# A change to a kernel

A Trainium2 kernel in raw Bass. Each change is traced through the code before it is run; then its result is given, and at the end why.

## The inputs

From the reference program:

~~~python
D_MODEL = 1024
BATCH = 1
SEQ = 2048
DEPTH = 1
DEC_BATCH = 8
DEC_SEQ = 4
PAST_LEN = 2048
PAGE_SIZE = 128
W_GROUP = D_MODEL // 4
D_MIX = 4 * W_GROUP
N_HEADS = 4
HEAD_DIM = W_GROUP // N_HEADS
N_IN_COLS = 9 * W_GROUP
CONV_A = 4
CONV_B = 3
RGLRU_C = 8.0
POOL_WINDOWS = (2, 4, 8, 16)
POOL_BUF = max(POOL_WINDOWS) - 1
POOL_GROUP = W_GROUP // len(POOL_WINDOWS)
D_FF = 4 * D_MODEL
Q_BLOCK = 128
SB_BIAS_INIT = -7.0
ALPHA = (2.0 * DEPTH) ** 0.25
BETA = (8.0 * DEPTH) ** -0.25
LN_EPS = 1e-5
kernel_name = "hybrid_parallel_heads_decode_step"
~~~

The reference program's inputs, by name, type and shape:

~~~text
x_prompt: float32 [1, 2048, 1024]
x_sample: float32 [8, 4, 1024]
cache_k: float32 [1, 160, 128, 4, 64]
cache_v: float32 [1, 160, 128, 4, 64]
state_rglru_h: float32 [1, 8, 256]
state_conv_a: float32 [1, 8, 3, 256]
state_conv_b: float32 [1, 8, 2, 256]
state_pool: float32 [1, 8, 15, 256]
page_table: int32 [8, 16]
ln_in_g: float32 [1024]
ln_in_b: float32 [1024]
w_in: float32 [1, 1024, 2304]
conv_a_w: float32 [1, 4, 256]
conv_a_b: float32 [1, 256]
lru_wa: float32 [1, 4, 64, 64]
lru_ba: float32 [1, 256]
lru_wx: float32 [1, 4, 64, 64]
lru_bx: float32 [1, 256]
lru_lambda: float32 [1, 256]
conv_b_w: float32 [1, 3, 256]
sb_bias: float32 [1, 4]
pool_w: float32 [1, 4, 64, 64]
pool_scale: float32 [1, 256]
w_out: float32 [1, 1024, 1024]
ln1_g: float32 [1, 1024]
ln1_b: float32 [1, 1024]
w_ff1: float32 [1, 1024, 4096]
w_ff2: float32 [1, 4096, 1024]
ln2_g: float32 [1, 1024]
ln2_b: float32 [1, 1024]
~~~

## The kernel

This version passes the check below. Parts that the changes do not touch are left out, as marked.

~~~python
from contextlib import ExitStack, contextmanager
import numpy as np
import concourse.bass as bass
from concourse import mybir
F32 = mybir.dt.float32
F32R = mybir.dt.float32r
I32 = mybir.dt.int32
ACT = mybir.ActivationFunctionType
ALU = mybir.AluOpType
P = 128
D = 1024
KT = D // P
# ... lines 13 to 16 left out
BLK = 416
NB = TOK // BLK
ROW = 104
NR = BLK // ROW
NC_IN = 18
# ... lines 22 to 50 left out
XA, GA, XB, GB, GC, Q, K, V, XP = range(9)
ORDER = [(g, c) for g in (XA, GA, XB, GC, GB, XP, K, V, Q) for c in (0, 1)]
AT = {gc: n for n, gc in enumerate(ORDER)}
K0 = AT[K, 0]
# ... lines 55 to 61 left out
    a = SEQ + halo
    return tile[:, a:a + DECB * (halo + DECT)].rearrange("p (b t) -> p b t", b=DECB)
def new_of(tile):
    return tile[:, SEQ:TOK].rearrange("p (b t) -> p b t", b=DECB)
def ext_at(tile, halo):
    a = LASTW + halo
    return tile[:, a:a + DECB * (halo + DECT)].rearrange("p (b t) -> p b t", b=DECB)
def tile_of(t, k):
    return t[:, bass.ds(k, 1), :].rearrange("p o t -> p (o t)")
# ... lines 71 to 81 stand in the diff
    if r < 56:
        return "up", b, 3, r - 48
    if b < NB - 1 and r < 64:
        return "out", b + 1, 0, r - 56
    return "down", b, 3, r % 8
def tile_at(n):
# ... lines 88 to 93 stand in the diff
    p = 2 * i + q % 2
    if q < 2:
# ... lines 96 to 102 stand in the diff
FIRST = [SETS.index((c, h, c)) for c in range(CH) for h in range(NH)]
FINAL = [SETS.index((c, h, 0)) for c in range(CH) for h in range(NH)]
ALONE = 20
SLOTS = N_UNITS + 4
SHARE = (50, 50, SLOTS - ALONE - 100)
SLOT_AT = {}
for _b, _n in enumerate(SHARE):
    for _j in range(_n):
        SLOT_AT[base_of(_b) + 8 + _j] = ALONE + sum(SHARE[:_b]) + _j
ROWS2 = (1, 2, 4, 6)
KORD = (0, 1, 2, 3, 6, 7, 4, 5)
NEED = (4, 8, 12, 16, 16)
GRP = 4
# ... lines 116 to 136 stand in the diff
LASTW = SEQ - (NB - 1) * BLK
SUNITS = 2 * 4 * DECB
K_AT, V_AT = 10, 33
# ... lines 140 to 150 stand in the diff
def v_made(h, a):
    return 2 * a + h // 2
def v_tiles_done(tau):
    return len(V_AT_STEP) + len([t for t in V_AT_SLOT if t < tau])
TOPS = [t for t in range(N_UNITS) if SETS[t // 4][0] == SETS[t // 4][2]]
def unit(t):
    v, i = divmod(t, 4)
    c, h, a = SETS[v]
    return v, i, CHW if a < c else (i + 1) * P, a == c
def build(nc, x_all, w_all, pvec, lnp, rows2, gates_a, gates_x, poolw, sbh, sbr, masks, ident_d, ck, cv, ptab,
          st_h, st_a, st_b, st_p, y_out, kv_out, so_out):
    ctx = ExitStack()
    with ctx:
        def sb(name, shape, dt=F32, stack=ctx):
            return stack.enter_context(nc.sbuf_tensor(name, shape, dt))
        def sem(name):
            return ctx.enter_context(nc.semaphore(name))
        proj_d = nc.dram_tensor("proj_scratch", (NC_IN, P, TOK), F32, kind="Internal").ap()
        x1_d = nc.dram_tensor("x1_scratch", (KT, P, TOK), F32, kind="Internal").ap()
        vt_d = nc.dram_tensor("v_scratch", (CH, 2, P, 2, 4 * P), F32, kind="Internal").ap()
        y_d = nc.dram_tensor("mixed_scratch", (KT, P, TOK), F32, kind="Internal").ap()
        PS = ctx.enter_context(nc.psum_tensor("PS", [P, 8, 512], F32))
        ident = sb("ident", [P, P])
# ... lines 174 to 185 left out
        std = sb("std", [P, 4])
# ... lines 187 to 192 left out
        with ExitStack() as e1:
            xlate = sb("x_late", [P, NB - 2, 2, KT, BLK], F32R, e1)
            stage = sb("stage", [P, STG, BLK], F32, e1)
# ... lines 196 to 227 left out
        def x_hi(b):
            return xearly[:, b, 0, :, :] if b < 2 else xlate[:, b - 2, 0, :, :]
        def x_lo(b):
            return xearly[:, b, 1, :, :] if b < 2 else xlate[:, b - 2, 1, :, :]
# ... lines 232 to 236 left out
        def wp_hi(p):
            if p >= NC_IN:
                return w_hi(p - NC_IN)
            return wh[:, p_slot(p), :] if p_slot(p) < 2 else whp[p_slot(p) - 2][:, :]
        def wp_lo(p):
            if p >= NC_IN:
                return w_lo(p - NC_IN)
            return wl[:, p_slot(p), :] if p_slot(p) < 2 else wlp[p_slot(p) - 2][:, :]
        with ExitStack() as e:
            ah = sb("a_hi", [P, KT, BLK], F32R, e)
            al = sb("a_lo", [P, KT, BLK], F32R, e)
            xr = sb("x_residual", [P, KT, BLK], F32, e)
# ... lines 249 to 251 left out
            hf = sb("h_full", [P, 2, BLK], F32, e)
# ... lines 253 to 304 left out
        s_root = sem("root_tried")
# ... lines 306 to 308 left out
        s_pst, s_ev1 = sem("proj_step_done"), sem("proj_evacuated")
# ... lines 310 to 341 left out
        s_ylow, s_yc, s_yc_st = sem("y_low_made"), sem("y_head_made"), sem("y_head_stored")
        s_yin, s_yin2, s_x1in = sem("y_in"), sem("y_attention_in"), sem("x1_in")
        s_afree = sem("a_pair_used")
        s_yh, s_yl = sem("y_hi_made"), sem("y_lo_made")
        s_step, s_oev, s_ft = sem("step_done"), sem("outproj_evacuated"), sem("forward_transposed")
        s_r, s_hf, s_hh, s_hl = sem("relu_made"), sem("h_full_made"), sem("h_hi_made"), sem("h_lo_made")
        s_fev = sem("mlp_evacuated")
        s_xfa, s_xfd = sem("x_full_even_made"), sem("x_full_odd_made")
        s_row, s_out, s_so = sem("row_scaled"), sem("y_stored"), sem("state_stored")
# ... lines 351 to 356 stand in the diff
                for n in (2, 3):
                    eng.wait_ge(s_t1st[n], 16 * (NB - 1))
            if b == NB - 1 and i >= 2:
                eng.wait_ge(s_t1st[i - 2], 16 * NB)
                eng.wait_ge(other, b * KT + k - 3)
            elif b:
                eng.wait_ge(s_t1st[i], 16 * b)
                eng.wait_ge(other, (b - 1) * KT + k + 1)
        def wait_apart(eng, sem, value):
            eng.wait_ge(sem, value)
            eng.nop(nofuse=True)
# ... lines 368 to 399 left out
        def _(sp):
# ... lines 401 to 404 left out
            def load_raw(p):
                if p >= 2:
                    sp.wait_ge(s_wl, p - 1)
                sp.dma_start(raw[:, p % 2, :], w_all[AT[PORD[p]] if p < NC_IN else p]).then_inc(s_raw[p % 2], 16)
# ... lines 409 to 418 left out
            def store_stage(j):
                p, b = P_STEPS[j]
                g, c = PORD[p]
                dst = kv_out[2 * (g == V) + c] if g in (K, V) else proj_d[AT[g, c]]
                sp.wait_ge(s_ev1, j + 1)
                sp.dma_start(dst[:, b * BLK:(b + 1) * BLK], stage[:, j % STG, :]).then_inc(s_stg[j % STG], 16)
            load_rows(0)
            const(ident[:, :], ident_d)
# ... lines 427 to 464 left out
            def load_weights(n):
                sp.wait_ge(s_wl, n + (NC_IN - 1))
                sp.dma_start(raw[:, n % 2, :], w_all[tile_at(n)]).then_inc(s_raw[n % 2], 16)
            def stored(g, half, c):
                if c < 2:
                    for d in range(c * CHW // BLK, (c * CHW + CHW - 1) // BLK + 1):
                        j = P_AT[P_OF[g, half], d]
                        sp.wait_ge(s_stg[j % STG], 16 * (j // STG + 1))
            def load_q(w):
                c, h = divmod(w, NH)
                stored(Q, h // 2, c)
                rows = proj_d[AT[Q, h // 2], HD * (h % 2):HD * (h % 2) + HD, c * CHW:(c + 1) * CHW]
# ... lines 477 to 480 left out
            def load_k(v):
                c, h, a = SETS[v]
                stored(K, h // 2, a)
                rows = kv_out[h // 2, HD * (h % 2):HD * (h % 2) + HD, a * CHW:(a + 1) * CHW]
                if v:
                    sp.wait_ge(s_klo, v)
                for half in range(2):
                    sp.dma_start(kst[HD * half:HD * half + HD, :], rows).then_inc(s_kin2, 16)
            def load_v_rows(m):
                a, pair = divmod(m, 2)
# ... lines 491 to 496 stand in the diff
                sp.wait_ge(s_vlo, m + 1)
                tile = vmk[:, :, :, :].rearrange("p h j c -> p (h j c)").bitcast(F32)
                sp.dma_start(vt_d[m // 2, m % 2].rearrange("p h c -> p (h c)"), tile).then_inc(s_vts, 16)
            def load_v(v):
                c, h, a = SETS[v]
                sp.wait_ge(s_vts, 16 * (v_made(h, a) + 1))
                if v:
                    sp.wait_ge(s_av, v)
                sp.dma_start(vhl[:, :, :].rearrange("p j c -> p (j c)").bitcast(F32), vt_d[a, h // 2, :, h % 2]).then_inc(s_vin3, 16)
            def attention(tau):
# ... lines 507 to 516 left out
                if tau % 4 == 3 and (tau - 7) // 4 in FINAL:
                    w = FINAL.index((tau - 7) // 4)
                    c, h = divmod(w, NH)
# ... lines 520 to 523 left out
            def load_x1(b):
                if b:
                    sp.wait_ge(s_fev, (b - 1) * FT + KT)
                sp.dma_start(xr[:, :, :], x1_d[:, :, cols(b)].rearrange("k p t -> p k t")).then_inc(s_x1in, 16)
# ... lines 528 to 545 left out
            def sample_inputs():
                sp.wait_ge(s_yc_st, 16 * CH * NH)
                sp.wait_ge(s_pt, 16)
                for c in range(2):
                    for n, src in enumerate((proj_d[AT[Q, c]], kv_out[c], kv_out[2 + c])):
                        sp.dma_start(kqs[:, 2 * n + c, :], src[:, SEQ:TOK]).then_inc(s_kqs, 16)
            def sample_pages(u):
                if u == 0:
                    sp.wait_ge(s_bt, NB * KT + 4 * KT)
# ... lines 555 to 561 stand in the diff
                    for tau in p_taus(j, half):
                        if tau:
                            attention(tau)
                if j in V_AT_STEP:
                    store_v_tile(V_AT_STEP[j])
                store_stage(j)
                if j + 2 in V_AT_STEP:
# ... lines 569 to 575 stand in the diff
                    load_k(0)
                    load_y(0)
                if j == FIN_AT + 15:
                    load_x1(0)
            for u in range(STG):
                sp.wait_ge(s_stg[u], STORES[u])
            for m in s_t1st:
                sp.wait_ge(m, 16 * NB)
            sp.wait_ge(s_so, 16)
            load_y_attention(0)
# ... lines 586 to 592 stand in the diff
                            sample_pages(u)
                    for u in range(RING, SUNITS, 2):
                        if r == (K_AT + (u - RING) // 2 if u < 32 + RING else V_AT + (u - 36) // 2):
                            sample_pages(u)
                if n + 4 < N_STEPS:
# ... lines 598 to 604 stand in the diff
                if b < NB - 1:
                    if r == (20 if b < 3 else 28):
                        load_x1(b + 1)
                    if r == (40 if b < 3 else 50):
                        load_y(b + 1)
                    if r == 52:
                        load_y_attention(b + 1)
                if b == 3:
# ... lines 613 to 625 left out
        def _(pe):
            def turn_back(b, k):
# ... lines 628 to 632 left out
                for j in range(NR):
                    ins = pe.transpose(PS[:, 4 + k % 4, j * ROW:(j + 1) * ROW], x_rows(b)[0:ROW, j, k * P:(k + 1) * P],
                                       ident[0:ROW, 0:ROW])
                ins.then_inc(s_bt, 1)
            def project(j, amid=(), turned=()):
                p, b = P_STEPS[j]
                pe.wait_ge(s_wl, p + 1)
                if j >= 3:
                    pe.wait_ge(s_ev1, j - 2)
                out = PS[:, j % 3, 0:BLK]
                for k in range(KT):
# ... lines 644 to 651 left out
                    pe.matmul(out, w_h, x_hi(b)[:, k, :], start=(k == 0), stop=False)
                    pe.matmul(out, w_h, x_lo(b)[:, k, :], start=False, stop=False)
                    ins = pe.matmul(out, w_l, x_hi(b)[:, k, :], start=False, stop=(k == KT - 1))
                ins.then_inc(s_pst, 1)
# ... lines 656 to 690 left out
            def turn(t):
# ... lines 692 to 695 left out
                for j in range(w // P):
                    ins = pe.transpose(PS[:, 5 + 2 * (t % 2), j * P:(j + 1) * P], sP[:, t % 3, j * P:(j + 1) * P], ident[:, :])
                ins.then_inc(s_tr, 1)
            def turn_v(m):
# ... lines 700 to 702 left out
                for j in range(4):
                    ins = pe.transpose(PS[:, 4, j * P:(j + 1) * P], vmk[:, 0, j, :].bitcast(F32), ident[:, :])
# ... lines 705 to 731 left out
            def sample_new():
                pe.wait_ge(s_kqs, 96)
                for hp in range(2):
                    ins = pe.transpose(PS[0:SMP, 4, hp * P:(hp + 1) * P], kqs[:, 4 + hp, :], ident[:, :])
# ... lines 736 to 738 left out
                pe.wait_ge(s_yc, CH * NH)
# ... lines 740 to 746 left out
            def sample_turn(u):
# ... lines 748 to 752 left out
                for hp in range(2):
                    for g in range(4):
                        ins = pe.transpose(PS[:, 4 + 2 * (u % 2) + hp, g * P:(g + 1) * P],
                                           pg[:, u % RING, g * 2 * P + hp * P:g * 2 * P + (hp + 1) * P], ident[:, :])
# ... lines 757 to 767 left out
            def sample_w_turn(k):
# ... lines 769 to 773 left out
                if k == 0:
                    pe.transpose(PS[0:SMP, 5, 0:P], sS[:, PAST:PAST + SMP], ident[:, :])
                for j in range(4):
                    t = 4 * (3 - k) + j
                    ins = pe.transpose(PS[:, 4 + 2 * (k % 2), j * P:(j + 1) * P], sS[:, t * P:(t + 1) * P], ident[:, :])
                ins.then_inc(s_wsT, 1)
            def sample_values(m):
                b, c = divmod(m, 4)
# ... lines 782 to 814 left out
                    sample_w_turn(r - (K_AT + 19))
                m = 2 * (r - 1 - V_AT) + half
                if 0 <= m < 32:
                    sample_values(m)
                if half == 1 and r - V_AT >= 3 and (r - V_AT - 3) % 2 == 0 and (r - V_AT - 3) // 2 < DECB:
                    sample_pairs((r - V_AT - 3) // 2)
            def free_bank(n):
                kind, b, q, i = step_at(n)
                if kind == "up":
# ... lines 824 to 829 stand in the diff
                kind, b, q, i = step_at(n)
                if 0 in groups:
# ... lines 832 to 844 stand in the diff
                        elif kind == "up" and q == 0:
                            pe.wait_ge(s_xl, (NB + b) * KT + k + 1)
                        elif kind == "out" and g % 2 == 0:
                            pe.wait_ge(s_yl, b * 4 + g // 2 + 1)
                    w_h, w_l = w_hi(n)[:, k * P:(k + 1) * P], w_lo(n)[:, k * P:(k + 1) * P]
                    pe.matmul(out, w_h, mh_[:, k, :], start=(g == 0), stop=False)
                    pe.matmul(out, w_h, ml_[:, k, :], start=False, stop=False)
                    ins = pe.matmul(out, w_l, mh_[:, k, :], start=False, stop=(g == KT - 1))
                    if kind == "up" and q == 3 and i == KT - 1 and b < NB - 1 and g in (1, 3, 5):
                        ins.then_inc(s_afree, 1)
                if KT - 1 in groups:
                    ins.then_inc(s_step, 1)
            def forward(src, e, j, lnb):
                for k in range(KT):
                    bank = 4 + 2 * (j % 2) + k // 4
                    ins = pe.transpose(PS[0:ROW, bank, (k % 4) * P:(k % 4 + 1) * P], src[:, k, j * ROW:(j + 1) * ROW], ident[:, :])
                ins.then_inc(s_ft, 1)
            def first_half(src):
                for j in range(NR):
                    for k in range(4):
                        ins = pe.transpose(PS[0:ROW, 4 + j, k * P:(k + 1) * P], src[:, k, j * ROW:(j + 1) * ROW], ident[:, :])
                    ins.then_inc(s_fh, 1)
            def second_half(src, done):
                for j in range(NR):
                    pe.wait_ge(s_fc, done + j + 1)
                    for k in range(4):
                        ins = pe.transpose(PS[0:ROW, 4 + j, k * P:(k + 1) * P], src[:, 4 + k, j * ROW:(j + 1) * ROW], ident[:, :])
                    ins.then_inc(s_ft, 1)
            def norm1_row(b, j):
                if j == 0:
                    pe.wait_ge(s_oev, (b + 1) * KT)
# ... lines 876 to 879 left out
                forward(xr, 0, j, 0)
            def norm1_back(b, ks):
                for k in ks:
                    if b == 0 and k < 4:
                        pe.wait_ge(s_natd, NR)
                        pe.wait_ge(s_nat, NATB + k + 1)
                    if b and k == 0:
                        pe.wait_ge(s_nat, NATB + b * NR + NR)
                    if k >= 4:
                        pe.wait_ge(s_xfd if k % 2 else s_xfa, XFB + b * 4 + (k - 4) // 2 + 1)
                    for j in range(NR):
                        ins = pe.transpose(PS[:, 4 + k % 4, j * ROW:(j + 1) * ROW], nat3[0:ROW, j, k * P:(k + 1) * P],
                                           ident[0:ROW, 0:ROW])
                    ins.then_inc(s_bt, 1)
            def norm2_row(b, j):
                if j == 0:
                    pe.wait_ge(s_fev, (b + 1) * FT)
                if j >= 2:
                    pe.wait_ge(s_row, b * NR + j - 1)
                forward(acc, 0, j, 0)
            pe.wait_ge(s_const, CONST_ALL)
            for j in range(NB * GRP, N_P):
                if j - 1 in A_AT:
# ... lines 903 to 909 stand in the diff
                    turn_v(V_AT_STEP[j])
# ... lines 911 to 927 stand in the diff
                if b >= 0:
                    if b < NB - 1 and r in (65, 67):
                        if r == 65 and b < len(SHARE):
                            attention_paused(ALONE + sum(SHARE[:b + 1]))
                        norm1_row(b + 1, r - 65)
                        norm1_row(b + 1, r - 64)
                    if b < NB - 1 and r in (69, 70, 71):
                        norm1_back(b + 1, (2 * r - 138, 2 * r - 137))
                    if b >= 1 and r == 0:
                        norm1_back(b, (6, 7))
# ... lines 938 to 949 left out
                elif n > 1:
                    dense(n)
            pe.wait_ge(s_fev, NB * FT)
            second_half(acc, NR)
        @block.scalar
        def _(act):
            own = Tally(act, s_act)
            def split_hi(p):
# ... lines 958 to 964 stand in the diff
                act.activation(dst, src, ACT.Identity, bias=nmr[0:ROW, col:col + 1], scale=rstd[0:ROW, col:col + 1]).then_inc(s_nat, 1)
            def block_std(b):
                act.wait_ge(s_ve, b + 1)
                act.activation(std[0:ROW, :], var[0:ROW, :], ACT.Sqrt).then_inc(s_std, 1)
            def block_norm(b):
                act.wait_ge(s_nmr, b + 1)
                for j in (0, 2):
                    row = x_rows(b)[0:ROW, j, :]
                    act.activation(row, row, ACT.Identity, bias=nmr[0:ROW, j:j + 1], scale=rstd[0:ROW, j:j + 1]).then_inc(s_nat, 2)
            def block_back(b, ks):
                for k in ks:
# ... lines 976 to 983 left out
                    act.activation(x_hi(b)[:, k, :], x_full(b, k), ACT.Copy).then_inc(s_xh, 1)
            def put_out(j):
                act.wait_ge(s_pst, j + 1)
                if j >= STG:
                    act.wait_ge(s_stg[j % STG], 16 * (j // STG))
                act.activation(stage[:, j % STG, :], PS[:, j % 3, 0:BLK], ACT.Copy).then_inc(s_ev1, 1)
            act.wait_ge(s_mzero, 1)
            act.activation(std[0:ROW, :], gsel[0:ROW, 0, 0, 0:NR], ACT.Sqrt).then_inc(s_root, 1)
            wait_apart(act, s_root, 1)
# ... lines 993 to 1017 left out
            def a_act(n):
                c, b = divmod(n, NB)
# ... lines 1020 to 1028 left out
                act.activation(aq[:, :], ar[:, :], ACT.Sqrt)
                act.wait_ge(s_ain[n % 2], A_IN[n])
                act.activation(ag[:, n % 2, :], ag[:, n % 2, :], ACT.Gelu_apprx_tanh).then_inc(s_aact, 1)
            def d_act(n):
# ... lines 1033 to 1035 left out
                act.activation(d6[:, :], PS[:, 5, 0:BLK], ACT.Copy, bias=0.0, scale=pv[:, n // NB, PSC:PSC + 1]).then_inc(s_dev, 1)
            def round_q(w):
# ... lines 1038 to 1040 left out
                act.activation(qs[:, w % 2, :], qst[:, :], ACT.Copy).then_inc(s_qhi, 1)
            def round_k(v):
                act.wait_ge(s_kin2, 32 * (v + 1))
                if v >= 2:
                    act.wait_ge(s_z, 4 * (v - 1))
                act.activation(khl[:, v % 2, 0, :], kst[:, :], ACT.Copy).then_inc(s_khi, 1)
            def round_v(m):
                act.wait_ge(s_vtr, m + 1)
                act.activation(vmk[:, :, :, 0:HD], PS[:, 4, :].rearrange("p (j h d) -> p h j d", h=2, d=HD), ACT.Copy).then_inc(s_vhi, 1)
            def sigmoids(t):
# ... lines 1051 to 1056 stand in the diff
                if t >= 5:
                    act.wait_ge(s_w, t - 4)
                    act.wait_ge(s_car, t)
                act.activation(nP[:, t % 5, 0:w], PS[:, 6, 0:w], ACT.Sigmoid, scale=-HD ** -0.5, bias=nbias_h[:, h:h + 1]).then_inc(s_sn, 1)
            def round_w(t):
                v, i, w, top = unit(t)
                act.wait_ge(s_tr, t + 1)
                if i == 0 and v:
                    act.wait_ge(s_av, v)
                nj = w // P
                act.activation(wth[:, 0:nj, i * P:(i + 1) * P], PS[:, 5 + 2 * (t % 2), 0:w].rearrange("p (j q) -> p j q", q=P),
                               ACT.Copy).then_inc(s_wth, 1)
            def low_part(w):
# ... lines 1070 to 1072 left out
                act.activation(ytm[:, :], PS[HD:P, 3, :], ACT.Copy).then_inc(s_ylow, 1)
# ... lines 1074 to 1086 left out
            def hi_ahead(n):
                if n >= N_STEPS:
                    return
                if n >= 3:
                    act.wait_ge(s_step, n - 2)
                act.wait_ge(s_raw[n % 2], 16 * (NC_IN // 2 + 1 + n // 2))
                act.activation(w_hi(n), raw[:, n % 2, :], ACT.Copy).then_inc(s_wh, 1)
            def hidden(n):
                kind, b, q, i = step_at(n)
                f = b * FT + q * KT + i
# ... lines 1097 to 1107 stand in the diff
                if b:
                    if g < 3:
                        act.wait_ge(s_afree, (b - 1) * 3 + g + 1)
                    else:
                        act.wait_ge(s_step, base_of(b - 1) + 56)
                act.activation(ah[:, k:k + 2, :], yin[:, k:k + 2, :], ACT.Copy).then_inc(s_yh, 1)
            def row_std(e):
                j = e % NR
                act.wait_ge(s_ve, NB + e + 1)
                act.activation(std[0:ROW, j:j + 1], var[0:ROW, j:j + 1], ACT.Sqrt).then_inc(s_std, 1)
# ... lines 1118 to 1124 left out
            def half_copies(done):
                for j in range(NR):
                    act.wait_ge(s_fh, done + j + 1)
                    act.activation(nat3[0:ROW, j, 0:512], PS[0:ROW, 4 + j, :], ACT.Copy).then_inc(s_fc, 1)
            def half_norms(e, n1):
                act.wait_ge(s_ve, NB + e + NR)
                act.activation(std[0:ROW, :], var[0:ROW, :], ACT.Sqrt).then_inc(s_std, NR)
# ... lines 1132 to 1140 left out
            def norm1_back(b, ks):
                for k in ks:
                    if k % 2 == 0:
                        act.wait_ge(s_bt, (NB + b) * KT + k + 1)
                        act.activation(xr[:, k, :], PS[:, 4 + k % 4, 0:BLK], ACT.Identity, bias=ln_gb[:, 3, k:k + 1],
                                       scale=ln_gb[:, 2, k:k + 1]).then_inc(s_xfa, 1)
                        wait_apart(act, s_xfa, XFB + b * 4 + k // 2 + 1)
                    else:
                        act.wait_ge(s_xfd, XFB + b * 4 + k // 2 + 1)
                    act.activation(ah[:, k, :], xr[:, k, :], ACT.Copy).then_inc(s_xh, 1)
            def norm2_std(b, j):
                row_std(NR * min(2 * b + 2, 2 * NB - 1) + j)
            def z_low(e):
# ... lines 1154 to 1162 left out
                act.activation(zlow[HD * half:HD * half + HD, 0:w], PS[HD - HD * half:P - HD * half, 3, at_:at_ + w], ACT.Copy).then_inc(s_zlow, 1)
# ... lines 1164 to 1169 left out
            def pages_hi(u):
# ... lines 1171 to 1178 left out
                act.activation(ghl[:, u % 2, 0, :], src, ACT.Copy).then_inc(s_ghi, 1)
            def sample_w_hi(k):
                act.wait_ge(s_wsT, k + 1)
                if k == 0:
                    act.activation(wnw[:, :, 0:16], PS[0:SMP, 5, 0:P].rearrange("p (b r) -> p b r", r=16), ACT.Copy)
                t = 4 * (3 - k)
                act.activation(wsp[:, t:t + 4, :, 0:16], PS[:, 4 + 2 * (k % 2), :].rearrange("p (j b r) -> p j b r", b=DECB, r=16),
                               ACT.Copy).then_inc(s_wsh, 1)
            def sample_rows(b):
# ... lines 1188 to 1190 left out
                act.activation(yrow[:, b % 2, :], PS[0:32, 3 + 3 * (b % 2), 0:2 * P], ACT.Copy).then_inc(s_yrow, 1)
            def sample(r):
                if r == K_AT - 1:
                    act.wait_ge(s_vnt, 1)
                    act.activation(vnw[:, 0, :], PS[0:SMP, 4, 0:2 * P], ACT.Copy).then_inc(s_vnh, 1)
# ... lines 1196 to 1209 left out
                    if 0 <= m < 32:
                        pages_hi(32 + m)
                if r - V_AT >= 2 and (r - V_AT - 2) % 2 == 0 and (r - V_AT - 2) // 2 < DECB:
                    sample_rows((r - V_AT - 2) // 2)
            for j in range((NB - 1) * GRP, N_P):
                if j == NB * GRP:
                    act.wait_ge(s_const, CONST_ALL)
                    act.wait_ge(s_lam, 1)
                    own.up(act.activation(lam[:, :, 1], lam[:, :, 0], ACT.Exp, scale=-1.0))
# ... lines 1219 to 1225 stand in the diff
                    round_v(V_AT_STEP[j])
                for half in range(2):
                    for tau in p_taus(j, half):
                        attention(tau)
                put_out(j)
                if j in SPLIT:
                    split_hi(SPLIT[j])
                if j >= N_P - 3:
                    split_y(0, j - (N_P - 3))
                if j in A_AT:
                    a_act(A_AT[j])
                if j - 1 in D_AT:
                    d_act(D_AT[j - 1])
# ... lines 1239 to 1262 stand in the diff
                if b >= 0 and n < N_STEPS:
                    if b < NB - 1 and r == 55:
                        for g in range(3):
                            split_y(b + 1, g)
                    if b < NB - 1 and r in (65, 67):
                        norm1_rows(b + 1, (r - 65, r - 64))
                    if b < NB - 1 and r in (69, 70, 71):
                        norm1_back(b + 1, (2 * r - 138, 2 * r - 137))
                    if b >= 1 and r == 0:
                        norm1_back(b, (6, 7))
# ... lines 1273 to 1276 left out
        def _(dve):
# ... lines 1278 to 1300 left out
            def block_nmr(b):
# ... lines 1302 to 1304 left out
                own.up(dve.reciprocal(rstd[0:ROW, :], std[0:ROW, :]))
# ... lines 1306 to 1312 left out
            def block_back(b, ks):
                for k in ks:
                    if k % 2:
# ... lines 1316 to 1319 left out
                        for d in (k - 1, k):
                            dve.wait_ge(s_xh, b * KT + d + 1)
                            dve.tensor_tensor(x_lo(b)[:, d, :], x_full(b, d), x_hi(b)[:, d, :].bitcast(F32), ALU.subtract).then_inc(s_xl, 1)
# ... lines 1323 to 1390 left out
            def a_conv(n):
                c, b = divmod(n, NB)
# ... lines 1393 to 1402 left out
            def a_rest(n):
                c, b = divmod(n, NB)
# ... lines 1405 to 1423 left out
            def b_mix(n):
                c, b = divmod(n, NB)
# ... lines 1426 to 1441 left out
            def d_mix(n):
                c, b = divmod(n, NB)
# ... lines 1444 to 1527 left out
                    round_v(V_AT_SLOT[tau])
                if tau % 4 == 3 and (tau - 7) // 4 in FINAL:
                    head(FINAL.index((tau - 7) // 4))
            def lo_ahead(n):
                if n >= N_STEPS:
                    return
                dve.wait_ge(s_wh, n + (NC_IN + 1))
                dve.tensor_tensor(w_lo(n), raw[:, n % 2, :], w_hi(n).bitcast(F32), ALU.subtract).then_inc(s_wl, 1)
# ... lines 1536 to 1542 stand in the diff
                    dve.scalar_tensor_tensor(out=xr[:, o, :], in0=xr[:, o, :], scalar=ALPHA, in1=ps, op0=ALU.mult,
                                             op1=ALU.add).then_inc(s_oev, 1)
                elif q == 0:
                    if o == 0 and b:
                        dve.wait_ge(s_ft, NR * (2 * b + 1))
                    dve.scalar_tensor_tensor(out=acc[:, o, :], in0=xr[:, o, :], scalar=ALPHA, in1=ps, op0=ALU.mult,
                                             op1=ALU.add).then_inc(s_fev, 1)
                else:
                    dve.tensor_tensor(acc[:, o, :], acc[:, o, :], ps, ALU.add).then_inc(s_fev, 1)
            def hidden_lo(n):
                kind, b, q, i = step_at(n)
                f = b * FT + q * KT + i
                dve.wait_ge(s_hh, f + 1)
                dve.tensor_tensor(hl[:, i, :], hf[:, f % 2, :], hh[:, i, :].bitcast(F32), ALU.subtract).then_inc(s_hl, 1)
# ... lines 1557 to 1569 left out
            def row_rstd(e):
                j = e % NR
                dve.wait_ge(s_std, NB + e + 1)
                op(dve.reciprocal(rstd[0:ROW, j:j + 1], std[0:ROW, j:j + 1]))
# ... lines 1574 to 1577 left out
            def half_rstd(e):
# ... lines 1579 to 1587 left out
                op(dve.reciprocal(rstd[0:ROW, :], std[0:ROW, :]))
# ... lines 1589 to 1623 left out
            def norm1_back(b, ks):
                for k in ks:
                    if k % 2:
                        dve.wait_ge(s_bt, (NB + b) * KT + k + 1)
                        dve.tensor_scalar(xr[:, k, :], PS[:, 4 + k % 4, 0:BLK], ln_gb[:, 2, k:k + 1], ln_gb[:, 3, k:k + 1],
                                          ALU.mult, ALU.add).then_inc(s_xfd, 1)
                for k in ks:
                    dve.wait_ge(s_xh, (NB + b) * KT + k + 1)
                    dve.tensor_tensor(al[:, k, :], xr[:, k, :], ah[:, k, :].bitcast(F32), ALU.subtract).then_inc(s_xl, 1)
# ... lines 1633 to 1644 left out
            def sample_new(part):
# ... lines 1646 to 1660 left out
                if part == 2:
# ... lines 1662 to 1666 left out
                    own.up(dve.tensor_tensor(sel[:, :], ident[0:32, 0:16], ident[0:32, 16:32], ALU.add))
# ... lines 1668 to 1733 left out
            for j in range(NB * GRP + 1, N_P):
                if j in A_AT:
                    a_conv(A_AT[j])
                if j - 3 in A_AT:
                    a_rest(A_AT[j - 3])
                if j in B_AT:
                    b_mix(B_AT[j])
                if j in D_AT:
                    d_mix(D_AT[j])
                if j == FIN_AT:
                    own.sync()
# ... lines 1745 to 1751 stand in the diff
                    round_v(V_AT_STEP[j])
                for half in range(2):
                    for tau in p_taus(j, half):
                        if tau:
                            scan(tau - 1)
                        attention(tau)
                if j >= N_P - 3:
                    split_y(0, j - (N_P - 3))
            lo_ahead(2)
# ... lines 1761 to 1770 stand in the diff
                if n and step_at(n - 1)[0] == "up":
                    hidden_lo(n - 1)
                if b == 3:
                    sample(r)
                if n:
# ... lines 1776 to 1787 stand in the diff
                    if b < NB - 1 and r == 55:
                        for g in range(3):
                            split_y(b + 1, g)
                    if b < NB - 1 and r in (65, 67):
                        norm1_rows(b + 1, (r - 65, r - 64))
                    if b < NB - 1 and r in (69, 70, 71):
                        norm1_back(b + 1, (2 * r - 138, 2 * r - 137))
                    if b >= 1 and r == 0:
                        norm1_back(b, (6, 7))
# ... lines 1797 to 1800 left out
        def _(pool):
# ... lines 1802 to 1808 left out
            pool.wait_ge(s_pst, NB * GRP)
# ... lines 1810 to 1813 left out
            def stored(g, c, b):
                for d in range(max(0, b - 1), b + 1):
                    j = P_AT[P_OF[g, c], d]
# ... lines 1817 to 1819 left out
            def with_halo(dst, g, c, b, halo, sem):
                n0 = LASTW if b == NB - 1 else BLK
                pool.dma_start(dst[:, 0 if b else halo:halo + n0], proj_d[AT[g, c], :, span(b, halo)]).then_inc(sem, 16)
            def a_load(n):
                c, b = divmod(n, NB)
# ... lines 1825 to 1830 left out
                pool.dma_start(ag[:, n % 2, :], proj_d[AT[GA, c], :, b * BLK:(b + 1) * BLK]).then_inc(s_ain[n % 2], 16)
                if b == NB - 1:
                    pool.dma_start(ext_at(x, BUFA)[:, :, BUFA:], new_of(proj_d[AT[XA, c]])).then_inc(s_ain[n % 2], 16)
                    pool.dma_start(ext_at(x, BUFA)[:, :, 0:BUFA], st_a[c]).then_inc(s_ain[n % 2], 16)
            def b_load(n):
                c, b = divmod(n, NB)
# ... lines 1837 to 1839 left out
                for g, dst in ((XB, bx), (GC, bc)):
                    stored(g, c, b)
                    pool.dma_start(dst[:, 0 if b else BUFB:BUFB + BLK], proj_d[AT[g, c], :, lo:(b + 1) * BLK]).then_inc(s_bin, 16)
                stored(GB, c, b)
                pool.dma_start(bg[:, :], proj_d[AT[GB, c], :, b * BLK:(b + 1) * BLK]).then_inc(s_bin, 16)
                if b == NB - 1:
                    pool.dma_start(ext_at(bu, BUFB)[:, :, 0:BUFB], st_b[c]).then_inc(s_bin, 16)
            def d_load(n):
                c, b = divmod(n, NB)
# ... lines 1849 to 1853 left out
                if b == NB - 1:
                    pool.dma_start(ext_at(x, BUFP)[:, :, BUFP:], new_of(proj_d[AT[XP, c]])).then_inc(s_din[n % 2], 16)
                    pool.dma_start(ext_at(x, BUFP)[:, :, 0:BUFP], st_p[c]).then_inc(s_din[n % 2], 16)
            def put(row, n, src, made, which):
                c, b = divmod(n, NB)
                pool.wait_ge(made, n + 1)
                pool.dma_start(y_d[row + c, :, b * BLK:(b + 1) * BLK], src).then_inc(s_mst[which], 16)
            for j in range(NB * GRP, N_P):
# ... lines 1862 to 1908 left out
def kernel(**inputs):
# ... lines 1910 to 1912 left out
    w_in = _tiles(f["w_in"][0], 1, NC_IN)[[2 * g + c for g, c in ORDER]]
# ... lines 1914 to 1943 left out
    outs = {"y_out": (TOK, D), "kv_out": (4, P, TOK), "so_out": (P, 2, SO_N)}
    nc = bacc.Bacc("TRN2", target_bir_lowering=False, num_devices=1)
    args = [nc.dram_tensor(k, a.shape, mybir.dt.from_np(a.dtype), kind="ExternalInput").ap() for k, a in arrays.items()]
    args += [nc.dram_tensor(k, s, F32, kind="ExternalOutput").ap() for k, s in outs.items()]
    build(nc, *args)
    got = run_bass_kernel_spmd(nc, [arrays], core_ids=[0]).results[0]
    y, kv, so = got["y_out"], got["kv_out"], got["so_out"]
# ... lines 1951 to 1965 left out
~~~

## The check

Each version is built for the chip and then run in the instruction-level simulator with its race detector on. The run must end, and the outputs must be finite and agree with the reference within bounds. A version can fail by a data race, a semaphore race, a deadlock, NaN or inf, wrong values, a read of memory that it has not written, or a refusal by the build. The simulator fills memory that was never written with NaN and refuses most reads of bytes that still belong to an earlier tile.

## Change 1, to the kernel above

~~~diff
--- before.py
+++ after.py
@@ -71,11 +71,13 @@
 def rev(ap):
     return ap[:, ::-1]
 def base_of(b):
-    return KT + STEPS_B * b
+    return PRE + STEPS_B * b
 def step_at(n):
     if n < KT:
         return "out", 0, 0, n
-    b, r = divmod(n - KT, STEPS_B)
+    if n < PRE:
+        return "late", 0, 0, n - KT
+    b, r = divmod(n - PRE, STEPS_B)
     if r < 48:
         q, i = divmod(r, 16)
         return ("up", b, q, i) if i < KT else ("down", b, q, i - KT)
@@ -88,6 +90,8 @@
     kind, b, q, i = step_at(n)
     if kind == "out":
         return NC_IN + i
+    if kind == "late":
+        return AT[V, i]
     if kind == "up":
         f = KT * q + i
         return f + (26 if f < 8 else 26 if f < 16 else 42)
@@ -96,7 +100,8 @@
         return 42 + p
     return p + (74 if p < 4 else 82)
 STEPS_B = FT + FT + KT
-N_STEPS = KT + NB * STEPS_B - KT
+PRE = KT + 2
+N_STEPS = PRE + NB * STEPS_B - KT
 CH = SEQ // CHW
 SETS = [(c, h, a) for c in range(CH) for h in range(NH) for a in range(c, -1, -1)]
 N_SETS, N_UNITS = len(SETS), 4 * len(SETS)
@@ -116,21 +121,21 @@
 FIN = NC_IN - GRP
 P_STEPS = [(p, b) for b in range(NB) for p in range(GRP)]
 P_STEPS += [(p, b) for p in range(GRP, FIN) for b in range(NB)]
-P_STEPS += [(p, b) for b in range(NB) for p in range(FIN, NC_IN)]
+P_STEPS += [(p, b) for b in range(NB) for p in range(FIN, NC_IN) if b < NB - 1 or p < NC_IN - 2]
 N_P = len(P_STEPS)
 P_AT = {pb: j for j, pb in enumerate(P_STEPS)}
 FIN_AT = P_AT[FIN, 0]
 STG = 4
 STORES = [16 * len(range(u, N_P, STG)) for u in range(STG)]
 PORD = [(XA, 0), (GA, 0), (XA, 1), (GA, 1), (XB, 0), (GC, 0), (GB, 0), (XP, 0), (XB, 1), (GC, 1), (GB, 1), (XP, 1)] + [
-    (g, c) for g in (K, V, Q) for c in (0, 1)]
+    (g, c) for g in (K, Q, V) for c in (0, 1)]
 P_OF = {gc: p for p, gc in enumerate(PORD)}
 A_AT = {21 + 3 * n: n for n in range(2 * NB)}
 B_AT = {j: n for n, j in enumerate((37, 40, 43, 46, 49, 55, 57, 59, 61, 63))}
 D_AT = {j: n for n, j in enumerate((50, 52, 54, 56, 58, 60, 62, 64, 66, 68))}
-SPLIT = {16: 4, 17: 5, 24: 6, 29: 7, 34: 8, 39: 9, 44: 10, 49: 11, 54: 12, 59: 13, 60: 14, 62: 15, 64: 16, 69: 17, 86: 18, 88: 19}
-SLOT_OF = {14: 2, 15: 3, 16: 0, 17: 1, 18: 2, 19: 0}
-FREED = {4: 0, 5: 1, 14: 2, 15: 3, 16: 12, 17: 13, 18: 14, 19: 16}
+SPLIT = {16: 4, 17: 5, 24: 6, 29: 7, 34: 8, 39: 9, 44: 10, 49: 11, 54: 12, 59: 13, 64: 14, 66: 15, 67: 16, 69: 17, 84: 18, 86: 19}
+SLOT_OF = {14: 0, 15: 3, 16: 2, 17: 1, 18: 2, 19: 0}
+FREED = {4: 0, 5: 1, 14: 12, 15: 3, 16: 2, 17: 13, 18: 16, 19: 14}
 A_IN = [16 * (2 * (n // 2 + 1) + 2 * len([m for m in range(n % 2, n + 1, 2) if m % NB == NB - 1])) for n in range(2 * NB)]
 B_IN = [16 * (3 * (n + 1) + (n + 1) // NB) for n in range(2 * NB)]
 D_IN = [16 * (n // 2 + 1 + 2 * len([m for m in range(n % 2, n + 1, 2) if m % NB == NB - 1])) for n in range(2 * NB)]
@@ -140,11 +145,11 @@
 def p_slot(p):
     return p if p < GRP else SLOT_OF.get(p, p % 2)
 def last_p_step(p):
-    return P_AT[p, NB - 1]
+    return P_AT[p, NB - 1] if (p, NB - 1) in P_AT else P_AT[p, NB - 2]
 def freed_by(p):
     return FREED.get(p, p - 2)
 def p_taus(j, half):
-    tau = 2 * (j - 80) + 1 + half
+    tau = 2 * (j - 78) + 1 + half
     return [tau] if 0 <= tau < ALONE else []
 V_AT_STEP = {78: 0, 81: 1, 83: 2}
 V_AT_SLOT = {24: 3, 40: 4, 60: 5, 80: 6, 110: 7}
@@ -351,6 +356,7 @@
         s_fh, s_fc, s_natd = sem("first_half_transposed"), sem("first_half_copied"), sem("first_half_normalised")
         s_gain, s_row2 = sem("second_half_gained"), sem("second_half_scaled")
         s_gb = sem("gb_in")
+        s_lev, s_late = sem("late_evacuated"), sem("late_stored")
         def place_free(eng, other, b, k):
             i = k // 2
             if b == NB - 1 and k < 2:
@@ -491,6 +497,8 @@
                 stored(V, pair, a)
                 if m:
                     sp.wait_ge(s_vts, 16 * m)
+                if a == CH - 1:
+                    sp.wait_ge(s_late, 32)
                 rows = vmk[:, 0, :, :].rearrange("p j c -> p (j c)").bitcast(F32)
                 sp.dma_start(rows, kv_out[2 + pair, :, a * CHW:(a + 1) * CHW]).then_inc(s_vin2, 16)
             def store_v_tile(m):
@@ -555,7 +563,7 @@
                     sp.wait_ge(s_out, 16 * NR * 3)
                 page_loads(sp, u)
             for j in range((NB - 1) * GRP, N_P):
-                if j == FIN_AT + 9:
+                if j == FIN_AT + 7:
                     load_q(1)
                     load_k(1)
                 for half in range(2):
@@ -569,7 +577,7 @@
                     load_v_rows(V_AT_STEP[j + 2])
                 if j in SPLIT:
                     load_raw(SPLIT[j] + 2)
-                if j == FIN_AT + 7:
+                if j == FIN_AT + 5:
                     for m in s_mst:
                         sp.wait_ge(m, 16 * 2 * NB)
                     load_q(0)
@@ -586,7 +594,7 @@
             sp.dma_start(ptb[:, :], ptab).then_inc(s_pt, 16)
             sp.dma_start(gb2[:, :, :], rows2).then_inc(s_gb, 16)
             for n in range(N_STEPS):
-                b, r = divmod(n - KT, STEPS_B)
+                b, r = divmod(n - PRE, STEPS_B)
                 if b == 3:
                     if r == 9:
                         for u in range(0, RING, 2):
@@ -598,7 +606,11 @@
                     load_weights(n + 4)
                 if n in SLOT_AT:
                     attention(SLOT_AT[n])
-                if n < KT:
+                if n - KT in (2, 3):
+                    i = n - KT - 2
+                    sp.wait_ge(s_lev, i + 1)
+                    sp.dma_start(kv_out[2 + i, :, (NB - 1) * BLK:], stage[:, i, :]).then_inc(s_late, 16)
+                if n < PRE:
                     continue
                 if b >= 1 and r - 1 in ROWS2:
                     store_row(b - 1, ROWS2.index(r - 1))
@@ -824,6 +836,8 @@
                     pe.wait_ge(s_r, b * FT + q * KT + i + 1)
                 elif kind == "down":
                     pe.wait_ge(s_fev, b * FT + q * KT + i + 1)
+                elif kind == "late":
+                    pe.wait_ge(s_lev, i + 1)
                 else:
                     pe.wait_ge(s_oev, b * KT + i + 1)
             def dense(n, groups=range(KT)):
@@ -832,13 +846,22 @@
                     pe.wait_ge(s_wl, n + (NC_IN + 1))
                     if n >= 3:
                         free_bank(n - 3)
+                    else:
+                        pe.wait_ge(s_ev1, N_P - 2 + n)
                 order = KORD if kind == "out" or (kind == "up" and q == 3 and i == KT - 1) else range(KT)
                 mh_, ml_ = (hh, hl) if kind == "down" else (ah, al)
-                out = PS[:, n % 3, 0:BLK]
+                if kind == "late":
+                    mh_, ml_ = x_hi(NB - 1), x_lo(NB - 1)
+                out = PS[:, (N_P + n) % 3, 0:BLK]
                 for g in groups:
                     k = order[g]
                     if b == 3 and n >= base_of(3) and g == 4:
                         sample(n - base_of(3), 1)
+                    if n == KT and g == 2:
+                        pe.wait_ge(s_oev, KT)
+                        second_half(xr, 0)
+                    if n == KT + 1 and g == 4:
+                        norm1_back(0, range(4))
                     if i == 0:
                         if kind == "down":
                             pe.wait_ge(s_hl, b * FT + q * KT + k + 1)
@@ -903,7 +926,7 @@
                     a_gates(A_AT[j - 1])
                 if j - 2 in D_AT:
                     d_product(D_AT[j - 2])
-                if j == FIN_AT + 9:
+                if j == FIN_AT + 7:
                     pe.wait_ge(s_agev, 4 * NB)
                     pe.wait_ge(s_dev, 2 * NB)
                 if j in V_AT_STEP:
@@ -911,17 +934,14 @@
                 for tau in p_taus(j, 0):
                     attention(tau)
                 project(j, p_taus(j, 1))
-            pe.wait_ge(s_ev1, N_P)
             for n in range(N_STEPS):
-                b, r = divmod(n - KT, STEPS_B)
+                b, r = divmod(n - PRE, STEPS_B)
                 if n == KT - 3:
                     attention_paused(ALONE)
                     pe.wait_ge(s_oev, 4)
                     first_half(xr)
-                if n == KT:
-                    pe.wait_ge(s_oev, KT)
-                    second_half(xr, 0)
-                    norm1_back(0, range(KT))
+                if n == PRE:
+                    norm1_back(0, range(4, KT))
                 if n == N_STEPS - 3:
                     pe.wait_ge(s_fev, NB * FT - 4)
                     first_half(acc)
@@ -958,7 +978,7 @@
                 act.wait_ge(s_raw[p % 2], 16 * (p // 2 + 1))
                 if p >= 4:
                     act.wait_ge(s_pst, last_p_step(freed_by(p)) + 1)
-                if p == FIN:
+                if p == FIN + 1:
                     act.wait_ge(s_mst[0], 16 * 2 * NB)
                 act.activation(wp_hi(p), raw[:, p % 2, :], ACT.Copy).then_inc(s_wh, 1)
             def norm(src, dst, j, col):
@@ -1051,6 +1071,8 @@
                 v, i, w, top = unit(t)
                 c, h, a = SETS[v]
                 act.wait_ge(s_z, t + 1)
+                if t == 0:
+                    act.wait_ge(s_pst, P_AT[NC_IN - 1, 1] + 1)
                 if t >= 3:
                     act.wait_ge(s_tr, t - 2)
                 act.activation(sP[:, t % 3, 0:w], PS[:, 6, 0:w], ACT.Sigmoid, scale=HD ** -0.5, bias=bias_h[:, h:h + 1])
@@ -1097,11 +1119,16 @@
                 act.wait_ge(s_step, n + 1)
                 if f >= 2:
                     act.wait_ge(s_hl, f - 1)
-                act.activation(hf[:, f % 2, :], PS[:, n % 3, 0:BLK], ACT.Relu).then_inc(s_r, 1)
+                if f == 0:
+                    act.wait_ge(s_late, 32)
+                act.activation(hf[:, f % 2, :], PS[:, (N_P + n) % 3, 0:BLK], ACT.Relu).then_inc(s_r, 1)
                 wait_apart(act, s_r, f + 1)
                 act.activation(hf[:, f % 2, :], hf[:, f % 2, :], ACT.Square).then_inc(s_hf, 1)
                 wait_apart(act, s_hf, f + 1)
                 act.activation(hh[:, i, :], hf[:, f % 2, :], ACT.Copy).then_inc(s_hh, 1)
+            def late_out(i):
+                act.wait_ge(s_step, KT + i + 1)
+                act.activation(stage[:, i, :], PS[:, (N_P + KT + i) % 3, 0:BLK], ACT.Copy).then_inc(s_lev, 1)
             def split_y(b, g):
                 k = KORD[2 * g]
                 act.wait_ge(s_yin2 if k == 4 else s_yin, 16 * (b + 1) if k == 4 else 32 * (b + 1))
@@ -1219,7 +1246,7 @@
                     act.wait_ge(s_lam, 2)
                     own.up(act.activation(lam[:, :, 3], lam[:, :, 2], ACT.Ln))
                     act.wait_ge(s_lam, 3)
-                if j == FIN_AT + 9:
+                if j == FIN_AT + 7:
                     round_q(0)
                     round_k(0)
                 if j in V_AT_STEP:
@@ -1239,24 +1266,31 @@
             hi_ahead(2)
             split_y(0, 3)
             for n in range(N_STEPS + 1):
-                b, r = divmod(n - KT, STEPS_B)
+                b, r = divmod(n - PRE, STEPS_B)
                 if 0 <= b < NB - 1 and r == 56:
                     split_y(b + 1, 3)
                 if n and step_at(n - 1)[0] == "up":
                     hidden(n - 1)
+                if n and step_at(n - 1)[0] == "late":
+                    late_out(n - 1 - KT)
                 if b == 3:
                     sample(r)
                 if n:
                     hi_ahead(n + 2)
                 if n in SLOT_AT:
                     attention(SLOT_AT[n])
-                b, r = divmod(n - KT, STEPS_B)
+                b, r = divmod(n - PRE, STEPS_B)
                 if n == KT - 3:
                     act.wait_ge(s_yl, 4)
                     half_copies(0)
+                    act.activation(std[0:ROW, :], ident[0:ROW, 0:NR], ACT.Sqrt).then_inc(s_root, 1)
+                    wait_apart(act, s_root, 2)
                 if n == KT:
                     half_norms(0, 0)
-                    norm1_back(0, range(KT))
+                if n == KT + 1:
+                    norm1_back(0, range(4))
+                if n == PRE:
+                    norm1_back(0, range(4, KT))
                 if n == N_STEPS - 3:
                     act.wait_ge(s_out, 16 * NR * (NB - 1))
                     half_copies(NR)
@@ -1536,7 +1570,7 @@
             def result(n):
                 kind, b, q, o = step_at(n)
                 dve.wait_ge(s_step, n + 1)
-                ps = PS[:, n % 3, 0:BLK]
+                ps = PS[:, (N_P + n) % 3, 0:BLK]
                 if kind == "out":
                     if o == 0:
                         dve.wait_ge(s_x1in, 16 * (b + 1))
@@ -1745,7 +1779,7 @@
                     dve.sem_inc(s_sodone, 1)
                 if j - 1 in SPLIT:
                     split_lo(SPLIT[j - 1])
-                if j == FIN_AT + 9:
+                if j == FIN_AT + 7:
                     round_q(0)
                     round_k(0)
                 if j in V_AT_STEP:
@@ -1761,10 +1795,10 @@
             split_y(0, 3)
             for n in range(N_STEPS + 1):
                 tau = SLOT_AT.get(n, -1)
-                b, r = divmod(n - KT, STEPS_B)
+                b, r = divmod(n - PRE, STEPS_B)
                 if 0 <= b < NB - 1 and r == 56:
                     split_y(b + 1, 3)
-                if n and step_at(n - 1)[0] != "up":
+                if n and step_at(n - 1)[0] in ("out", "down"):
                     result(n - 1)
                 if 1 <= tau < N_UNITS + 1:
                     scan(tau - 1)
@@ -1776,12 +1810,17 @@
                     lo_ahead(n + 2)
                 if tau >= 0:
                     attention(tau)
-                b, r = divmod(n - KT, STEPS_B)
+                b, r = divmod(n - PRE, STEPS_B)
                 if n == KT - 3:
                     half_stats(0)
                 if n == KT:
                     norm1_halves()
-                    norm1_back(0, range(KT))
+                if n == KT + 1:
+                    norm1_back(0, (0, 1))
+                    norm1_back(0, (2, 3))
+                if n == PRE:
+                    norm1_back(0, (4, 5))
+                    norm1_back(0, (6, 7))
                 if n == N_STEPS - 3:
                     half_stats(NR)
                 if b >= 0 and n < N_STEPS:
~~~

### Trace

1. The hunks in order.
 - PRE = KT + 2 = 10 moves `base_of`; `step_at` gains kind "late" for n = 8, 9. `tile_at` maps these to AT[V, i], and N_STEPS grows by 2.
 - P_STEPS drops (16, 4) and (17, 4). PORD ends K, Q, V. SPLIT, SLOT_OF, FREED, `last_p_step` and `p_taus` change.
 - New semaphores are s_lev and s_late. `load_v_rows` waits s_late 32 when a == 3.
 - SP issues load_q, load_k and load_y two steps earlier, and stores the late V blocks at n - KT in (2, 3).
 - PE changes `free_bank`, uses bank (N_P + n) % 3, reads x_hi(4)/x_lo(4), and nests second_half and norm1_back in the late steps.
 - ACT changes the s_mst wait, the s_pst wait in `sigmoids`, the s_late wait in `hidden`, `late_out`, a Sqrt into std, and the split of norm1_back. DVE follows with bank indices and the same split.

2. Constants. NB = 5, GRP = 4, FIN = 14. P_STEPS has 20 + 50 + 18 = 88 entries and FIN_AT = 70. The last two are p 14 and 15 at b = 4 (j = 86, 87). P 16 and 17 are V, whose b = 4 columns now come from steps 8 and 9. AT[V, 0] = 14 and AT[V, 1] = 15, matching the ORDER in which w_in is laid out.

3. Do PSUM banks 0 to 2 stay ordered? Step n = 0 uses bank 88 % 3 = 1. Its wait is s_ev1 >= 86, which covers j = 85, also bank 1. Steps 1 and 2 wait for 87 and 88, covering j = 86 and 87. Step 8 uses bank 0 after s_oev 6; step 9 uses bank 1 after s_oev 7. Step 11 reuses bank 0 after s_lev 1, and step 12 reuses bank 1 after s_lev 2. These close.

4. Do the projection weight slots hold?
 - p 14 takes slot 0 after p 12 (last j = 64, split at 64).
 - p 15 takes slot 3 after p 3.
 - p 16 takes slot 2 after p 2.
 - p 17 takes slot 1 after p 13 (last j = 69).
 - 18 takes slot 2 after p 16 (last j = 84); 19 takes slot 0 after p 14 (last j = 86).

 The s_mst wait moved to p 15, the first reuse of slots 2 and 3, and ACT reaches p 16 later. Closed.

5. Does V data arrive before load_v_rows? m = 0 needs P_AT[16, 1] = 76 and loads at j = 76, after store_stage(76). m = 1 needs 77 and loads at 79. m = 2 needs 80 and loads at 81. m = 6 and 7 wait s_late 32 and come at slots 77 and 107. `sample_inputs` follows them on SP. Closed.

6. May `late_out` overwrite stage[0] and stage[1] while older stores read them? SP waits all STORES before load_y_attention(0). ACT waits s_yin2 in split_y(0, 3) before its dense loop. That chain orders it. Whether yin, qst or kst share bytes with xearly is in left-out lines.

7. Does the nested norm1 run? PE step 8 at g == 2 waits s_oev 8, given by result(7) in DVE iteration 8. PE step 9 at g == 4 waits s_natd and s_nat, produced in iteration 8 of DVE and ACT. ACT iteration 9 runs late_out(0) (s_step 9), hi_ahead(11) (s_step 9), then norm1_back(0..3). PE supplies s_bt from inside step 9. Before step 10 PE waits s_xfa/s_xfd for k - 4, already given. No cycle there. The added Sqrt reads ident, which is loaded, and waits s_root 2 after its own increment.

8. Can `hidden`'s new wait be met? `if f == 0: act.wait_ge(s_late, 32)` runs for step 10 (b = 0, q = 0, i = 0), in ACT iteration n = 11 through `hidden(n - 1)`. It stands before `if n: hi_ahead(n + 2)`, so hi_ahead(13) follows that wait. s_late reaches 32 only after both stores; SP issues them in its iterations n = 10 (i = 0) and n = 11 (i = 1).

9. Where is the second store in SP iteration 11? The order is `if n + 4 < N_STEPS: load_weights(n + 4)`, then SLOT_AT, then `if n - KT in (2, 3)`. So load_weights(15) is first. It waits `s_wl, n + (NC_IN - 1)` = 15 + 17 = 32.

10. Who makes s_wl 32? The P phase makes 18 for p 0 to 17 and two more for 18 and 19, which are dense weights 0 and 1. Then lo_ahead(n) makes count n + 19, the same number dense(n) waits for as `n + (NC_IN + 1)`. Count 32 is lo_ahead(13). DVE runs it in iteration 11 as `lo_ahead(n + 2)` and first waits s_wh >= 13 + 19 = 32. That increment comes from hi_ahead(13).

11. Is hi_ahead(13) reachable otherwise? The only calls are hi_ahead(2) before the loop and hi_ahead(n + 2) from n = 1 on, so weight 13 is split only in ACT iteration 11. One iteration earlier is fine: load_weights(14) waits 31, made from hi_ahead(12) in ACT iteration 10, before hidden(10). After it SP issues the first late store, so s_late stands at 16.

12. The chain closes on itself. ACT in hidden(10) waits s_late 32. SP waits s_wl 32 ahead of the second late store. DVE waits s_wh 32 for weight 13, and ACT would give that only after hidden(10). One DMA gives 16, so 32 needs both. Timing does not matter, because each engine's waits are in program order. PE can finish steps 10 to 12 (weight 12 is made) and then stalls at step 13.

13. Weighing. Banks, slots, V sourcing and the stage overwrite close. The possible overlap from the earlier loads depends on unseen placement and is not established. The cycle of step 12 is certain on every schedule, at step 11 of the dense loop. The forecast is a hang, with ACT, SP and DVE waiting on one another.

Verdict before the run: it deadlocks (chance of passing: 4 in 100).

### Result

The version deadlocked.

~~~text
DeadlockException: Deadlock detected!
simulate(): machine quiescent with 20 timeline(s) still parked — deadlock:
  core 0 I-19999: parked on SemWait { wait: SyncWait { sync_type: semaphore, id: 235, ant_name: Some("late_stored"), wait_mode: sem_ge_imm, wait_value: Some(32), wait_reg: None }, receive_overhead_ns: 8 }
  core 0 I-25725: parked on SemWait { wait: SyncWait { sync_type: semaphore, id: 220, ant_name: Some("h_hi_made"), wait_mode: sem_ge_imm, wait_value: Some(1), wait_reg: None }, receive_overhead_ns: 7 }
  core 0 I-29629: parked on SemWait { wait: SyncWait { sync_type: semaphore, id: 199, ant_name: Some("scan_made"), wait_mode: sem_ge_imm, wait_value: Some(20), wait_reg: None }, receive_overhead_ns: 35 }
[cut]
~~~

## Trying a fix

Steps 9 to 12: the printed `late_stored` wait for 32 is ACT's `hidden(10)`; the `h_hi_made` wait for 1 is DVE's `hidden_lo(10)`, ahead of `lo_ahead(13)`. The second late store must precede `load_weights(15)`; keeping the wait still protects `stage`. The message is cut.

~~~diff
--- before.py
+++ after.py
@@ -603,12 +603,12 @@
                         if r == (K_AT + (u - RING) // 2 if u < 32 + RING else V_AT + (u - 36) // 2):
                             sample_pages(u)
+                if n - KT in (2, 3):
+                    i = n - KT - 2
+                    sp.wait_ge(s_lev, i + 1)
+                    sp.dma_start(kv_out[2 + i, :, (NB - 1) * BLK:], stage[:, i, :]).then_inc(s_late, 16)
                 if n + 4 < N_STEPS:
                     load_weights(n + 4)
                 if n in SLOT_AT:
                     attention(SLOT_AT[n])
-                if n - KT in (2, 3):
-                    i = n - KT - 2
-                    sp.wait_ge(s_lev, i + 1)
-                    sp.dma_start(kv_out[2 + i, :, (NB - 1) * BLK:], stage[:, i, :]).then_inc(s_late, 16)
                 if n < PRE:
                     continue
~~~

In SP iteration 11 the store now needs only `s_lev` 2, which `late_out(1)` gives in ACT iteration 10, before `hidden(10)`. Both stores then complete without weight 13, and `load_weights(15)` follows. Weights up to 13 are already requested, so the move adds no cycle. The remaining risk is a race that the hang hid: the loads moved to `FIN_AT + 5`, or buffers sharing bytes with `stage` or `x_late` at left-out lines. Chance of passing: 77 in 100.

The patched version passed the check.

The run confirms the cure in the simulator only, as no chip ran it; neither store's move was tested alone. The wait stays. The requests for weights 14 and 15 now stand behind the late stores' `s_lev` waits, but those waits add no dependency: `load_weights(14)` and `load_weights(15)` already wait for `s_wl` 31 and 32, and ACT calls `hi_ahead(12)` and `hi_ahead(13)`, which those counts need, only after `late_out(1)`. "must precede `load_weights(15)`" is too strong: another queue could carry the second store. That `stage` shares bytes with `h_full` rests on left-out lines.

## Why change 1 failed

The deciding rule comes from the code: a wait cannot be met by work placed behind it in the same engine's stream, or by work on another engine placed behind a wait that itself needs work behind the first wait. Before the change there were no late stores, and `hidden` waited on no store. A chip would hang too, since the waits are in the program; no chip run is shown.

The trace in hindsight. The forecast was right, and steps 8 to 11 reach the real cycle. The counts 32 for s_late, s_wl and s_wh recompute, as do the 88 projection steps and the banks.

Step 12 is false where it says "DVE waits s_wh 32 for weight 13". In iteration 11 DVE calls `hidden_lo(10)` before `lo_ahead(13)` and stops on s_hh 1. The cycle stands, since `hidden(10)` gives that too.

Step 5's slot loads rest on left-out lines of `attention`. Step 6's doubt about bytes shared by the moved loads was left open; the patched version passes with those loads unchanged.

To carry over. When a new store feeds a wait on another engine, check what stands before the store in the stream that issues it. A prefetch there may need work that the waiting engine issues only behind that wait.
